# A change to a kernel

A Trainium2 kernel in raw Bass. Each change is traced through the code before it is run; then its result is given, and at the end why.

## The inputs

From the reference program:

~~~python
D_MODEL = 1024
BATCH = 1
SEQ = 256
DEPTH = 2
DEC_BATCH = 8
DEC_SEQ = 4
PAST_LEN = 2048
PAGE_SIZE = 128
N_A_LAYERS = DEPTH // 2
N_B_LAYERS = DEPTH - N_A_LAYERS
N_DENSE = (DEPTH + 1) // 2
N_MOE = DEPTH // 2
CONV_CH = D_MODEL
CONV_W = 31
HEAD_DIM = 64
N_HEADS = D_MODEL // HEAD_DIM
N_KV_HEADS = 4
GROUP = N_HEADS // N_KV_HEADS
WINDOW = 128
BLOCK = WINDOW
NUM_BUCKETS = 32
MAX_DISTANCE = 128
D_FF = 2816
N_EXPERTS = 8
TOP_K = 2
D_FF_EXPERT = 3584
EPS = 1e-6
kernel_name = 'yoco_conformer_swa_sink_moe_step'
_drawn_inputs = setup_inputs
def setup_inputs(seed: int = 0) -> dict:
    key = jax.random.key(seed)
    ks = iter(jax.random.split(key, 40))
    def nrm(shape, scale):
        return jax.random.normal(next(ks), shape, jnp.float32) * scale
    def gain(shape):
        return 1.0 + nrm(shape, 0.02)
    HD = N_HEADS * HEAD_DIM
    return {
        'x_prompt': nrm((BATCH, SEQ, D_MODEL), 1.0),
        'x_sample': nrm((DEC_BATCH, DEC_SEQ, D_MODEL), 1.0),
        'state_conv': nrm((N_A_LAYERS, DEC_BATCH, CONV_W - 1, CONV_CH), 0.5),
        'cache_k_win': nrm((DEC_BATCH, WINDOW, N_KV_HEADS, HEAD_DIM), 1.0),
        'cache_v_win': nrm((DEC_BATCH, WINDOW, N_KV_HEADS, HEAD_DIM), 1.0),
        'g_conv_norm': gain((N_A_LAYERS, D_MODEL)),
        'w_pw1': nrm((N_A_LAYERS, D_MODEL, 2 * CONV_CH), D_MODEL ** -0.5),
        'b_pw1': nrm((N_A_LAYERS, 2 * CONV_CH), 0.02),
        'w_dw': nrm((N_A_LAYERS, CONV_W, CONV_CH), CONV_W ** -0.5),
        'b_dw': nrm((N_A_LAYERS, CONV_CH), 0.02),
        'g_ln': gain((N_A_LAYERS, CONV_CH)),
        'b_ln': nrm((N_A_LAYERS, CONV_CH), 0.02),
        'w_pw2': nrm((N_A_LAYERS, CONV_CH, D_MODEL), CONV_CH ** -0.5),
        'b_pw2': nrm((N_A_LAYERS, D_MODEL), 0.02),
        'g_kv_norm': gain((D_MODEL,)),
        'w_kv': nrm((D_MODEL, 2 * N_KV_HEADS * HEAD_DIM), D_MODEL ** -0.5),
        'g_k_norm': gain((HEAD_DIM,)),
        'g_attn_norm': gain((N_B_LAYERS, D_MODEL)),
        'w_q': nrm((N_B_LAYERS, D_MODEL, HD), D_MODEL ** -0.5),
        'g_q_norm': gain((N_B_LAYERS, HEAD_DIM)),
        'sinks': nrm((N_B_LAYERS, N_HEADS), 1.0),
        'w_o': nrm((N_B_LAYERS, HD, D_MODEL), HD ** -0.5),
        'rel_bias': nrm((NUM_BUCKETS, N_HEADS), 0.5),
        'g_ffn_norm': gain((N_DENSE, D_MODEL)),
        'w_gate': nrm((N_DENSE, D_MODEL, D_FF), D_MODEL ** -0.5),
        'w_up': nrm((N_DENSE, D_MODEL, D_FF), D_MODEL ** -0.5),
        'w_down': nrm((N_DENSE, D_FF, D_MODEL), D_FF ** -0.5),
        'g_moe_norm': gain((N_MOE, D_MODEL)),
        'w_router': nrm((N_MOE, D_MODEL, N_EXPERTS), D_MODEL ** -0.5),
        'w_e_gate': nrm((N_MOE, N_EXPERTS, D_MODEL, D_FF_EXPERT), D_MODEL ** -0.5),
        'w_e_up': nrm((N_MOE, N_EXPERTS, D_MODEL, D_FF_EXPERT), D_MODEL ** -0.5),
        'w_e_down': nrm((N_MOE, N_EXPERTS, D_FF_EXPERT, D_MODEL), D_FF_EXPERT ** -0.5),
    }
def setup_inputs(seed=0):
    import zlib
    import numpy as np
    out = dict(_drawn_inputs(seed))
    spreads = {}
    factors = {'g_kv_norm': 8.09,
     'g_attn_norm': 27.073,
     'g_q_norm': 35.761,
     'sinks': 18.446,
     'g_ffn_norm': 3.633,
     'b_ln': 2.754,
     'g_moe_norm': 8.0}
    for name, (base, spread) in spreads.items():
        noise = np.random.default_rng([zlib.crc32(name.encode()), seed]).standard_normal(out[name].shape)
        drawn = base * np.exp(spread * noise) if base else spread * noise
        out[name] = __import__('jax').numpy.asarray(drawn.astype(out[name].dtype))
    for name, factor in factors.items():
        out[name] = (out[name] * factor).astype(out[name].dtype)
    return out
~~~

## The kernel

This version passes the check below. Parts that the changes do not touch are left out, as marked.

~~~python
from contextlib import ExitStack
import numpy as np
import concourse.bass as bass
from concourse import mybir
F32 = mybir.dt.float32
F32R = mybir.dt.float32r
I32 = mybir.dt.int32
ALU = mybir.AluOpType
ACT = mybir.ActivationFunctionType
AX = mybir.AxisListType
P = 128
D = 1024
KT_D = D // P
SEQ, NB, DS = 256, 8, 4
NS = NB * DS
T = SEQ + NS
TT = [(0, 128), (128, 128), (256, NS)]
CW = 31
HD, NH, NKV, GR = 64, 16, 4, 4
WIN = 128
# ... lines 21 to 23 left out
EPS = 1e-6
# ... lines 25 to 30 left out
LAND, RING = 6, 4
# ... lines 32 to 38 left out
PE_CHANNELS = [1, 3, 5, 7]
# ... lines 40 to 52 left out
U_V = U_K + 1
U_Q = U_V + 1
# ... lines 55 to 74 left out
def build(nc, io):
    with ExitStack() as ctx:
        def sb(name, shape, dt=F32, stack=ctx):
            return stack.enter_context(nc.sbuf_tensor(name, shape, dt))
        def sem(name):
            return ctx.enter_context(nc.semaphore(name))
        bank = [ctx.enter_context(nc.psum_tensor(f"bank{i}", [P, 512], F32)) for i in range(8)]
        STAT, MEAN = bank[7], bank[6]
        land = [sb(f"land{i}", [P, UNIT]) for i in range(LAND)]
        w_hi = [sb(f"w_hi{i}", [P, UNIT], F32R) for i in range(RING)]
        w_lo = [sb(f"w_lo{i}", [P, UNIT], F32R) for i in range(RING)]
# ... lines 86 to 88 left out
        sq = sb("sq", [P, 2, T])
        stats = sb("stats", [P, 2, T])
        sd, rr = stats[:, 0, :], stats[:, 1, :]
        raw = sb("raw", [P, RAW, T])
        g_q8 = sb("g_q8", [P, 1])
        phases = [0]
        def phase(*tensors):
            phases[0] += 1
            with ExitStack() as stack:
                return [sb(f"{n}_{phases[0]}", s, dt, stack) for n, s, dt in tensors]
        conv_mem = phase(("H_hi", [P, KT_D, T], F32R), ("H_lo", [P, KT_D, T], F32R),
                         ("gate_s", [P, 2, T], F32), ("Up", [P, KT_D, SEQ + CW - 1], F32),
                         ("Us", [P, KT_D, NB, DS + CW - 1], F32), ("C", [P, KT_D, T], F32),
                         ("win", [P, NB, DS, CW], F32), ("odd", [P, SEQ], F32), ("w_dw", [P, KT_D, CW], F32),
                         ("diag", [P, len(GROUPS), TAPS, P], F32), ("relb", [NREL, NH], F32),
                         ("buckets", [NREL, RLEN], F32), ("rb", [NH, RLEN], F32))
        H_hi, H_lo, gate_s, Up, Us, C, win, odd, w_dw, diag, relb, buckets, rb = conv_mem
        _, _, gate_f, A_hi, A_lo = phase(
            ("H_hi", [P, KT_D, T], F32R), ("H_lo", [P, KT_D, T], F32R), ("gate_f", [P, 2, T], F32),
            ("A_hi", [P, FH + 1, T], F32R), ("A_lo", [P, FH + 1, T], F32R))
# ... lines 109 to 120 stand in the diff
        bias_c = raw_flat[:, 1024:1024 + WIN]
        bias_n = small[:, 0, 28:28 + DS]
        r_tok = small[:, 1, 28:31]
        pTc = sq[:].rearrange("p a t -> p (a t)")[:, 0:512]
        pTn = stats[:].rearrange("p a t -> p (a t)")[0:NS, 0:512]
        moe = [("d_hi0", [P, UNIT], F32R), ("d_hi1", [P, UNIT], F32R),
# ... lines 127 to 132 left out
        (d_hi0, d_hi1, d_lo0, d_lo1, oe_hi, oe_lo, pick, PT, tok, slot_row, slot_gate, next_gate, slot_of, gate_of, lg, rt,
         cmp_, top, trips, xe_hi, xe_lo, xt, silu_g, he, heT_hi, heT_lo) = phase(
            *moe, ("xe_hi", [P, D], F32R), ("xe_lo", [P, D], F32R), ("xt", [SLOTS, D], F32),
            ("silu_g", [P, CH], F32), ("he", [SLOTS, CH], F32), ("heT_hi", [P, CH], F32R), ("heT_lo", [P, CH], F32R))
        Hm, H_tok, zero_row = phase(*moe, ("Hm", [P, KT_D, T], F32), ("H_tok", [P, 3, D], F32),
# ... lines 138 to 142 left out
        def c(name):
            return con[:, CON[name][0]:CON[name][1]]
        ident = c("ident")
        router = vec[:, VEC["router"][0]:VEC["router"][1]].rearrange("p (k e) -> p k e", k=KT_D)
        landed = [sem(f"landed{i}") for i in range(LAND)]
        hi_done = sem("hi_done")
        split = sem("split")
        used = sem("used")
        d_hi_done = sem("d_hi_done")
        d_split = sem("d_split")
        d_used = sem("d_used")
        in_vec, in_con, in_rel, in_state = (sem(n) for n in ("in_vec", "in_con", "in_rel", "in_state"))
        in_x = [sem(f"in_x{i}") for i in range(4)]
        sq_ready, sq_summed, sd_ready, rr_ready = (sem(n) for n in
                                                   ("sq_ready", "sq_summed", "sd_ready", "rr_ready"))
        raw_ready, h_hi_ready = sem("raw_ready"), sem("h_hi_ready")
        h_ready = [sem("h_ready_even"), sem("h_ready_odd")]
        dve_seq = sem("dve_seq")
        rel_sum, rb_ready, rb_stored = sem("rel_sum"), sem("rb_ready"), sem("rb_stored")
        sig_ready, u_ready, up_zero = sem("sig_ready"), sem("u_ready"), sem("up_zero")
        diag_ready, diag_used, cv_done, cp_ready = (sem(n) for n in ("diag_ready", "diag_used", "cv_done", "cp_ready"))
        in_dw, cs_ready = (sem(n) for n in ("in_dw", "cs_ready"))
        c_ready, mean_ready, xc_ready, ln_ready = (
            sem(n) for n in ("c_ready", "mean_ready", "xc_ready", "ln_ready"))
        pw2_done, x_conv = sem("pw2_done"), sem("x_conv")
        g_scaled, silu_ready, a_raw, a_hi_ready, a_ready = (
            sem(n) for n in ("g_scaled", "silu_ready", "a_raw", "a_hi_ready", "a_ready"))
        down_done, x_ffn = sem("down_done"), sem("x_ffn")
        kq_done, kq_sq, kq_ms, kq_sd, kq_ready = (
            sem(n) for n in ("kq_done", "kq_sq", "kq_ms", "kq_sd", "kq_ready"))
        v_done, v_ready, in_kc, in_vc = sem("v_done"), sem("v_ready"), sem("in_kc"), sem("in_vc")
        in_bias = [sem("in_bias0"), sem("in_bias1")]
        sc_done, s_ready, nm_ready, es_arg, p_ready, pn_ready = (
            sem(n) for n in ("sc_done", "s_ready", "nm_ready", "es_arg", "p_ready", "pn_ready"))
# ... lines 177 to 182 stand in the diff
        hm_ready, lg_done, lg_ready, htok_done, htok_ready, ex_ready, sel_ready, pos_done, route_ready = (
            sem(n) for n in ("hm_ready", "lg_done", "lg_ready", "htok_done", "htok_ready", "ex_ready",
                             "sel_ready", "pos_done", "route_ready"))
        h_stored, rt_inverse, htok_scaled, rows_placed, rows_ready, gates_ready, xt_ready, oe_hi_ready, zero_made, pick_zero, zero_stored, rows_seen, gate_kept = (
            sem(n) for n in ("h_stored", "rt_inverse", "htok_scaled", "rows_placed", "rows_ready", "gates_ready",
                             "xt_ready", "oe_hi_ready", "zero_made", "pick_zero",
                             "zero_stored", "rows_seen", "gate_kept"))
        P_ready, gathered, xe_hi_ready, xe_ready, PT_done, PT_ready = (
            sem(n) for n in ("P_ready", "gathered", "xe_hi_ready", "xe_ready", "PT_done", "PT_ready"))
        esilu_ready, he_ready, heT_done, heT_hi_ready, heT_ready = (
            sem(n) for n in ("esilu_ready", "he_ready", "heT_done", "heT_hi_ready", "heT_ready"))
        oe_ready, y_done, y_added = (
            sem(n) for n in ("oe_ready", "y_done", "y_added"))
        stored, conv_stored, kv_stored = sem("stored"), sem("conv_stored"), sem("kv_stored")
# ... lines 197 to 200 left out
        owner = [i for i in range(len(STEPS)) for _ in range(TURNS[i + 1] - TURNS[i])]
        OUT_STEPS = [i for i, _step in enumerate(STEPS) if _step is None or _step[0] % 2 == 1]
        FIRST_UNITS = [(0, 0), (0, 1), (1, 0), (1, 1)]
        def sample_out(rows, ng, i):
            return bank[6][rows, 256 * ng:256 * ng + 256].rearrange("p (b i g t) -> p i g b t", b=NB, i=2, g=GR)[:, i]
        def sample_rows(dst, rows, ng):
            return dst[rows, GR * ng:GR * ng + GR, SEQ:T].rearrange("p g (b t) -> p g b t", b=NB)
# ... lines 208 to 210 left out
        def probs(s):
            w = (STEPS[s][1] + 1) * P
            if P_HOME[s] == 2:
                return P3[:, :, 0:w]
            return S[:, P_HOME[s], 0:GR * w].rearrange("p (g s) -> p g s", g=GR)
# ... lines 216 to 222 left out
        def _(sp):
# ... lines 224 to 260 left out
        def _(pe):
# ... lines 262 to 387 left out
            for t in range(2):
# ... lines 389 to 392 left out
                last.then_inc(kq_done, 1)
            pe.wait_ge(kq_done, 2)
            pe.sem_inc(used, 1)
            def head_mean(i):
                pe.wait_ge(kq_sq, i + 1)
                if i >= 2:
                    pe.wait_ge(kq_sd, i - 1)
                pe.matmul(bank[4 + i % 2][:, 0:T], c("mean_head"), sq[:, i % 2, :], start=True,
                          stop=True).then_inc(kq_ms, 1)
            pe.wait_ge(split, U_V + 1)
            for i, (t0, nt) in enumerate(TT):
                for k in range(KT_D):
                    a = k * 256
                    last = mm3(bank[2 + i // 2][0:nt, 256 * (i % 2):256 * (i % 2) + 256],
                               H(k, t0, t0 + nt), (w_hi[U_V % RING][:, a:a + 256], w_lo[U_V % RING][:, a:a + 256]),
                               k == 0, k == KT_D - 1)
                if i < 2:
                    head_mean(i)
            last.then_inc(v_done, 1)
            pe.wait_ge(v_done, 1)
            pe.sem_inc(used, 1)
            pe.wait_ge(rr_ready, 4)
# ... lines 415 to 420 stand in the diff
                pe.wait_ge(kq_copied, t + 1 if t < 2 else max(2, t - 1))
                if t == 2:
                    pe.wait_ge(v_ready, 1)
                for k in range(KT_D):
                    if t == 0:
                        wait_h(4, k)
                    last = mm3(bank[t % 4][:, 0:T], wblock(n, KT_D * (t % 2) + k), G(k),
                               k == 0, k == KT_D - 1)
                last.then_inc(kq_done, 1)
                if t % 2:
# ... lines 431 to 443 stand in the diff
                        pair, half = divmod(b, 2)
                        at = (WIN + NS) * (pair % 2)
                        out = bank[2 * (s % 2) + pair // 2][64 * half:64 * half + 64, :]
                        for ng in range(2):
                            pe.matmul(out[:, at:at + WIN], QZ[:, ng, b, :], KC[:, ng, b, 0:WIN],
                                      start=(ng == 0), stop=(ng == 1))
                        for ng in range(2):
                            last = pe.matmul(out[:, at + WIN:at + WIN + NS], QZ[:, ng, b, :], K[:, ng, SEQ:T],
                                             start=(ng == 0), stop=(ng == 1))
# ... lines 453 to 455 left out
                ng, i = divmod(n, 2)
                rows = slice(HD * i, HD * i + HD)
                for g in range(GR):
                    q = Q[rows, GR * ng + g, P * b:P * b + P]
                    if b == 0:
                        last = pe.matmul(bank[2 * (s % 2)][:, P * g:P * g + P], q, K[rows, ng, 0:P],
                                         start=True, stop=True)
                    else:
                        last = pe.matmul(bank[2 * (s % 2) + g // 2][:, 2 * P * (g % 2):2 * P * (g % 2) + 2 * P],
                                         q, K[rows, ng, 0:2 * P], start=True, stop=True)
# ... lines 466 to 472 stand in the diff
                for m in range(TURNS[s], TURNS[s + 1]):
                    kb = m - TURNS[s]
                    if m >= 2:
                        pe.wait_ge(pT_ready, m - 1)
                    for g in range(GR):
                        out = bank[4 + m % 2][:, P * g:P * g + P]
                        if STEPS[s] is None:
                            src = SS[:, g, 0:WIN] if kb == 0 else SS[:, g, WIN:WIN + NS]
                            last = pe.transpose(out if kb == 0 else out[0:NS, :], src, ident)
                        else:
                            last = pe.transpose(out, probs(s)[:, g, P * kb:P * kb + P], ident)
                    last.then_inc(pT_done, 1)
            def attend(s):
                if STEPS[s] is None:
# ... lines 487 to 489 left out
                    for ng in range(2):
                        out = bank[6][:, 256 * ng:256 * ng + 256]
                        pe.matmul(out, V[0:NS, 2, P * ng:P * ng + P],
                                  pTn.rearrange("p (b n r) -> p b n r", b=NB, n=2)[:, :, ng, :], start=True, stop=False)
                        for b in range(NB):
                            a = 64 * b + 32 * ng
                            last = pe.matmul(out[:, 32 * b:32 * b + 32], VC[:, b, P * ng:P * ng + P],
                                             pTc[:, a:a + 32], start=False, stop=(b == NB - 1))
                    last.then_inc(pv_done, 1)
# ... lines 499 to 504 stand in the diff
                    m = TURNS[s] + kb
                    pe.wait_ge(pT_ready, m + 1)
                    last = pe.matmul(bank[6 + b][HD * i:HD * i + HD, :], V[:, kb, HD * n:HD * n + HD],
# ... lines 508 to 514 stand in the diff
                if s + 2 < len(STEPS):
                    scores(s + 2)
                if s >= 1:
                    attend(s - 1)
                turn_probs(s)
            attend(len(STEPS) - 1)
            def route_sums(k):
# ... lines 522 to 526 left out
                for i, (t0, nt) in enumerate(TT):
                    last = pe.matmul(STAT[0:nt, i:i + 1], sq[:, k % 2, t0:t0 + nt], c("mean_d")[:, 0:1],
# ... lines 529 to 666 left out
        def _(act):
# ... lines 668 to 670 left out
            def hi_to(m):
                nonlocal n_hi
                while n_hi < min(m, DENSE):
                    n = n_hi
                    act.wait_ge(landed[n % LAND], 16 * (n // LAND + 1))
                    if n >= RING:
                        act.wait_ge(used, n - RING + 1)
                    cols = DOWN_LAST * P if n in (U_DOWN[0] + DOWN_UNITS - 1, U_DOWN[1] + DOWN_UNITS - 1) else UNIT
                    act.copy(w_hi[n % RING][:, 0:cols], land[n % LAND][:, 0:cols]).then_inc(hi_done, 1)
                    n_hi += 1
            def square(q, src, k):
                if KT_D * q + k >= 2:
                    act.wait_ge(sq_summed, KT_D * q + k - 1)
                act.activation(sq[:, k % 2, :], src[:, k, :], ACT.Square).then_inc(sq_ready, 1)
            def root(q):
                act.wait_ge(sq_summed, KT_D * (q + 1))
                act.activation(sd[:], STAT[:, 0:T], ACT.Sqrt, bias=c("eps")).then_inc(sd_ready, 1)
            def h_hi(a, k, dst):
                m = h_number(a, k)
                act.wait_ge(raw_ready, m + 1)
                act.copy(dst[:, k, :], raw[:, m % RAW, :]).then_inc(h_hi_ready, 1)
# ... lines 692 to 700 left out
            def diagonals(m, g):
                if m >= 1:
                    act.wait_ge(diag_used, len(GROUPS) * (m - 1) + g + 1)
                for w in GROUPS[g]:
                    act.activation(diag[:, g, w - GROUPS[g][0], :], ident, ACT.Identity,
                                   scale=w_dw[:, PE_CHANNELS[m], w:w + 1]).then_inc(diag_ready, 1)
            def conv_out(m):
                act.wait_ge(cv_done, m + 1)
                act.activation(C[:, PE_CHANNELS[m], 0:SEQ], bank[4 + m % 2][:, 0:SEQ], ACT.Identity,
                               bias=v("b_dw", PE_CHANNELS[m])).then_inc(cp_ready, 1)
# ... lines 711 to 714 left out
            for j in range(KT_D):
# ... lines 716 to 719 left out
                act.activation(gate_s[:, j % 2, :], bank[2 * (j % 2) + 1][:, 0:T], ACT.Sigmoid,
                               bias=v("b_g", j)).then_inc(sig_ready, 1)
# ... lines 722 to 734 left out
            for k in range(KT_D):
# ... lines 736 to 738 left out
                act.activation(raw[:, m % RAW, :], C[:, k, :], ACT.Silu, bias=v("b_ln", k)).then_inc(raw_ready, 1)
# ... lines 740 to 771 left out
            act.dma_start(KC[:], io["kc"]).then_inc(in_kc, 16)
            act.dma_start(VC[:], io["vc"]).then_inc(in_vc, 16)
            hi_to(U_K + RING)
            def head_copy(i):
                act.wait_ge(kq_done, i + 1)
                act.copy(K[:, i, :] if i < 2 else Q[:, i - 2, :], bank[i if i < 2 else (i - 2) % 4][:, 0:T]).then_inc(kq_copied, 1)
            def head_square(i):
                src = K[:, i, :] if i < 2 else Q[:, i - 2, :]
                act.wait_ge(kq_scaled, i + 1)
                if i >= 2:
                    act.wait_ge(kq_ms, i - 1)
                act.activation(sq[:, i % 2, :], src, ACT.Square).then_inc(kq_sq, 1)
            def head_root(i):
                act.wait_ge(kq_ms, i + 1)
                if i >= 2:
                    act.wait_ge(kq_ready, i - 1)
                act.activation(raw[:, 2 + i % 2, :], bank[4 + i % 2][:, 0:T], ACT.Sqrt, bias=c("eps")).then_inc(kq_sd, 1)
            head_copy(0)
            head_copy(1)
            head_square(0)
            head_square(1)
            act.wait_ge(h_ready[0], 5 * KT_D // 2)
            act.wait_ge(h_ready[1], 5 * KT_D // 2)
            head_root(0)
            head_root(1)
            act.wait_ge(rt_done, 1)
            act.copy(r_tok[:, 0:2], bank[6][:, 0:2])
            act.copy(r_tok[0:NS, 2:3], bank[6][0:NS, 2:3]).then_inc(rt_ready, 1)
            act.wait_ge(rt_ready, 1)
            for i, (t0, nt) in enumerate(TT):
                last = act.activation(V[0:nt, i, :], bank[2 + i // 2][0:nt, 256 * (i % 2):256 * (i % 2) + 256],
# ... lines 803 to 819 stand in the diff
                for g in range(GR):
                    if STEPS[s] is None:
                        part = SS[:, g, :]
                    else:
                        part = probs(s)[:, g, :]
                    act.activation(part, part, ACT.Exp, bias=sm[:, 4 + g:5 + g], accum_out=sm[:, 8 + g:9 + g])
                act.wait_ge(es_arg, s + 1)
                act.activation(sm[:, 16:20], sm[:, 12:16], ACT.Exp).then_inc(p_ready, 1)
                if STEPS[s] in ((0, 1), (1, 1)):
                    n = STEPS[s][0]
                    act.wait_ge(s_ready, s + 1)
                    act.dma_start(bias[:, n], toeplitz(GR * (n + 2), GR, P, P - 1, 2 * P)).then_inc(in_bias[n], 16)
            def o_hi(s):
                act.wait_ge(pv_done, s + 1)
                if STEPS[s] is None:
                    for ng in range(2):
                        for i in range(2):
                            rows = slice(HD * i, HD * i + HD)
                            last = act.copy(sample_rows(H_hi, rows, ng), sample_out(rows, ng, i))
                else:
                    n, b = STEPS[s]
                    ng = n // 2
                    last = act.copy(H_hi[:, GR * ng:GR * ng + GR, P * b:P * b + P],
                                    bank[6 + b][:, :].rearrange("p (g q) -> p g q", g=GR))
# ... lines 844 to 846 left out
            for s in range(len(STEPS)):
# ... lines 848 to 851 left out
                for m in range(TURNS[s], TURNS[s + 1]):
                    act.wait_ge(pT_done, m + 1)
                    if m >= 2:
                        act.wait_ge(pv_done, owner[m - 2] + 1)
                    if STEPS[s] is not None:
                        act.copy(pT[:, m % 2, :], bank[4 + m % 2][:, :]).then_inc(pT_ready, 1)
                    elif m == TURNS[s]:
                        act.copy(pTc, bank[4 + m % 2][:, :]).then_inc(pT_ready, 1)
# ... lines 860 to 866 stand in the diff
                            act.dma_start(dst[64 * two:64 * two + 64, :],
                                          bass.AP(tensor=io["rel_rows"].tensor, offset=first,
                                                  ap=[[per_head, NH], [RLEN - 1, DS], [1, cols]])).then_inc(in_bias_s, 16)
            o_hi(len(STEPS) - 1)
            def expert_hi(trip, ch, j):
                u = 3 * ch + j
                act.wait_ge(landed[(DENSE + u) % LAND], trip * (16 * UPE // LAND) + 16 * ((DENSE + u) // LAND + 1))
                if j < 2:
                    n = DENSE + 2 * ch + j
                    act.wait_ge(used, trip * (2 * NCH) + n - RING + 1)
                    act.copy(w_hi[n % RING][:], land[(DENSE + u) % LAND][:]).then_inc(hi_done, 1)
# ... lines 878 to 880 left out
            def h_tok(h):
# ... lines 882 to 886 left out
                for i, (t0, nt) in enumerate(TT):
                    if h == 0:
                        act.copy(H_tok[0:nt, i, 0:512], bank[4 + i][0:nt, :]).then_inc(htok_ready, 1)
                    else:
                        act.activation(H_tok[0:nt, i, 512:1024], bank[4 + i][0:nt, :], ACT.Identity,
                                       scale=rt[0:nt, i:i + 1]).then_inc(htok_ready, 1)
# ... lines 893 to 900 left out
            act.activation(rt[:], STAT[:, 0:3], ACT.Sqrt, bias=c("eps")).then_inc(sd_ready, 1)
# ... lines 902 to 922 left out
            with act.Fori(0, n_trips) as trip:
# ... lines 924 to 954 left out
                for h in range(2):
                    act.activation(oe_hi[:, 512 * h:512 * h + 512], bank[2 + h][:, :], ACT.Identity,
                                   scale=slot_gate[:, 0:1]).then_inc(oe_hi_ready, 1)
# ... lines 958 to 960 left out
        def _(dve):
            count = [0]
            def seq(ins):
                count[0] += 1
                ins.then_inc(dve_seq, 1)
                dve.wait_ge(dve_seq, count[0])
            n_lo = 0
            def lo_to(m):
                nonlocal n_lo
                while n_lo < min(m, DENSE):
                    n = n_lo
                    cols = DOWN_LAST * P if n in (U_DOWN[0] + DOWN_UNITS - 1, U_DOWN[1] + DOWN_UNITS - 1) else UNIT
                    dve.wait_ge(hi_done, n + 1)
                    dve.tensor_tensor(w_lo[n % RING][:, 0:cols], land[n % LAND][:, 0:cols],
                                      w_hi[n % RING][:, 0:cols].bitcast(F32), ALU.subtract).then_inc(split, 1)
                    n_lo += 1
            def inverse_root(q):
                dve.wait_ge(sd_ready, q + 1)
                dve.reciprocal(rr[:], sd[:]).then_inc(rr_ready, 1)
# ... lines 980 to 985 left out
            def gained(a, gain, k):
                m = h_number(a, k)
                dve.wait_ge(h_ready[m % 2], m // 2 - 1)
                dve.tensor_scalar(raw[:, m % RAW, :], X[:, k, :], v(gain, k), None, ALU.mult).then_inc(raw_ready, 1)
# ... lines 990 to 995 left out
            for k in range(KT_D):
# ... lines 997 to 999 left out
                dve.scalar_tensor_tensor(out=raw[:, m % RAW, :], in0=X[:, k, :], scalar=v("g_conv", k), in1=rr[:],
                                         op0=ALU.mult, op1=ALU.mult).then_inc(raw_ready, 1)
# ... lines 1002 to 1006 left out
            def tap(j, w):
# ... lines 1008 to 1016 left out
                else:
                    dve.wait_ge(dve_seq, tap_done[w % 2])
                    ins = dve.scalar_tensor_tensor(out=acc, in0=x, scalar=w_dw[:, j, w:w + 1], in1=acc,
# ... lines 1020 to 1023 left out
                if w == CW - 1:
                    dve.wait_ge(dve_seq, count[0])
                    dve.tensor_tensor(C[:, j, 0:SEQ], C[:, j, 0:SEQ], odd[:], ALU.add).then_inc(c_ready, 1)
            def sample_conv(j):
# ... lines 1028 to 1035 left out
                dve.tensor_scalar(out, out, v("b_dw", j), None, ALU.add).then_inc(cs_ready, 1)
# ... lines 1037 to 1039 left out
            for j in range(KT_D):
# ... lines 1041 to 1047 left out
                dve.scalar_tensor_tensor(out=Up[:, j, CW - 1:CW - 1 + SEQ], in0=bank[2 * (j % 2)][:, 0:SEQ],
                                         scalar=v("b_a", j), in1=gate_s[:, j % 2, 0:SEQ],
                                         op0=ALU.add, op1=ALU.mult).then_inc(u_ready, 1)
# ... lines 1051 to 1070 left out
            for k in range(KT_D):
                dve.scalar_tensor_tensor(out=C[:, k, :], in0=C[:, k, :], scalar=v("g_ln", k), in1=rr[:],
                                         op0=ALU.mult, op1=ALU.mult).then_inc(ln_ready, 1)
            for k in range(1, KT_D, 2):
                h_lo_odd(1, k, H_hi, H_lo)
            for d in range(KT_D):
                dve.wait_ge(pw2_done, d + 1)
                dve.scalar_tensor_tensor(out=X[:, d, :], in0=bank[d % 4][:, 0:T], scalar=v("b_pw2", d),
                                         in1=X[:, d, :], op0=ALU.add, op1=ALU.add).then_inc(x_conv, 1)
# ... lines 1080 to 1088 left out
            for half in range(2):
                for i in range(FH):
# ... lines 1091 to 1094 left out
                    dve.tensor_tensor(gate_f[:, f % 2, :], bank[2 * (f % 2)][:, 0:T], rr[:],
                                      ALU.mult).then_inc(g_scaled, 1)
# ... lines 1097 to 1104 left out
                    dve.tensor_tensor(raw[:, f % RAW, :], gate_f[:, f % 2, :], bank[2 * (f % 2) + 1][:, 0:T],
                                      ALU.mult).then_inc(a_raw, 1)
                for d in range(KT_D):
# ... lines 1108 to 1112 left out
                    dve.tensor_tensor(X[:, d, :], sd[:], X[:, d, :], ALU.add).then_inc(x_ffn, 1)
                    if half == 1:
# ... lines 1115 to 1119 left out
                        if d >= 1:
                            h_lo_odd(4, d - 1, G_hi, G_lo)
                if half == 0:
                    lo_to(U_GU[1] + 3)
            h_lo_odd(4, KT_D - 1, G_hi, G_lo)
            inverse_root(3)
            lo_to(U_K + RING)
            def head_norm(i, out, gain):
                dve.wait_ge(kq_sd, i + 1)
                seq(dve.reciprocal(raw[:, i % 2, :], raw[:, 2 + i % 2, :]))
                dve.scalar_tensor_tensor(out=out, in0=out, scalar=gain, in1=raw[:, i % 2, :],
                                         op0=ALU.mult, op1=ALU.mult).then_inc(kq_ready, 1)
            dve.wait_ge(h_ready[0], 5 * KT_D // 2)
            dve.wait_ge(h_ready[1], 5 * KT_D // 2)
            head_norm(0, K[:, 0, :], v("g_k"))
            head_norm(1, K[:, 1, :], v("g_k"))
            lo_to(U_V + RING)
            dve.wait_ge(in_kc, 16)
# ... lines 1138 to 1147 stand in the diff
                if STEPS[s] is None:
                    dve.wait_ge(in_bias_s, 64)
                    own = c("own_new").rearrange("p (a b t) -> p a b t", a=4, b=NB)
                    seq(dve.tensor_tensor(bias_o[:], own, bias_n.unsqueeze(1).unsqueeze(1).to_broadcast([P, 4, NB, DS]), ALU.add))
                    for h in range(2):
                        src = bank[2 * (s % 2) + h][:, 0:2 * (WIN + NS)].rearrange("p (a s) -> p a s", a=2)
                        dve.tensor_tensor(SS[:, 2 * h:2 * h + 2, 0:WIN], src[:, :, 0:WIN],
                                          bias_c.unsqueeze(1).to_broadcast([P, 2, WIN]), ALU.add)
                        last = dve.tensor_tensor(SS[:, 2 * h:2 * h + 2, WIN:WIN + NS], src[:, :, WIN:WIN + NS],
                                                 bias_o[:, 2 * h:2 * h + 2].rearrange("p a b t -> p a (b t)"), ALU.add)
                    last.then_inc(s_ready, 1)
                    dve.wait_ge(s_ready, s + 1)
                    seq(dve.tensor_reduce(sm[:, 0:4], SS[:], AX.X, ALU.max))
                    seq(dve.tensor_scalar(sm[:, 0:4], sm[:, 0:4], v("sink_row"), None, ALU.max))
                    dve.tensor_scalar(sm[:, 4:8], sm[:, 0:4], -1.0, None, ALU.mult).then_inc(nm_ready, 1)
                    dve.wait_ge(nm_ready, s + 1)
                    dve.tensor_scalar(sm[:, 12:16], sm[:, 4:8], v("sink_row"), None, ALU.add).then_inc(es_arg, 1)
                    return
                n, b = STEPS[s]
                w = (b + 1) * P
# ... lines 1168 to 1178 stand in the diff
                                      AX.X, ALU.max))
                seq(dve.tensor_tensor(sm[:, 0:4], sm[:, 0:4], v("sinks", GR * n, GR), ALU.max))
                dve.tensor_scalar(sm[:, 4:8], sm[:, 0:4], -1.0, None, ALU.mult).then_inc(nm_ready, 1)
                dve.tensor_tensor(sm[:, 12:16], v("sinks", GR * n, GR), sm[:, 0:4],
                                  ALU.subtract).then_inc(es_arg, 1)
            def normalise(s):
                sm = small[:, s % 2, :]
                dve.wait_ge(p_ready, s + 1)
                seq(dve.tensor_tensor(sm[:, 20:24], sm[:, 8:12], sm[:, 16:20], ALU.add))
                seq(dve.reciprocal(sm[:, 20:24], sm[:, 20:24]))
                for g in range(GR):
                    if STEPS[s] is None:
                        part = SS[:, g, :]
                    else:
                        part = probs(s)[:, g, :]
                    last = dve.tensor_scalar(part, part, sm[:, 20 + g:21 + g], None, ALU.mult)
                last.then_inc(pn_ready, 1)
            def o_lo(s):
                dve.wait_ge(o_hi_ready, OUT_STEPS.index(s) + 1)
                if STEPS[s] is None:
                    for ng in range(2):
                        for i in range(2):
                            rows = slice(HD * i, HD * i + HD)
                            last = dve.tensor_tensor(sample_rows(H_lo, rows, ng), sample_out(rows, ng, i),
                                                     sample_rows(H_hi, rows, ng).bitcast(F32), ALU.subtract)
                else:
                    n, b = STEPS[s]
                    ng = n // 2
                    last = dve.tensor_tensor(H_lo[:, GR * ng:GR * ng + GR, P * b:P * b + P],
                                             bank[6 + b][:, :].rearrange("p (g q) -> p g q", g=GR),
                                             H_hi[:, GR * ng:GR * ng + GR, P * b:P * b + P].bitcast(F32),
                                             ALU.subtract)
                last.then_inc(o_ready, 1)
            soft_args(0)
            for s in range(len(STEPS)):
                if s + 1 < len(STEPS):
# ... lines 1215 to 1221 stand in the diff
            lo_to(DENSE)
            def expert_lo(trip, ch, j):
                n, slot = DENSE + 2 * ch + j, (DENSE + 3 * ch + j) % LAND
                dve.wait_ge(hi_done, trip * (2 * NCH) + n + 1)
                dve.tensor_tensor(w_lo[n % RING][:], land[slot][:], w_hi[n % RING][:].bitcast(F32),
# ... lines 1227 to 1233 left out
            seq(dve.tensor_reduce(top[:, 13:14], c("before"), AX.X, ALU.add))
            for i, (t0, nt) in enumerate(TT):
                dve.tensor_scalar(tok[:, i, 0:1], top[:, 13:14], float(T - t0 - (P - 1)), None, ALU.add)
            for d in range(KT_D):
                dve.wait_ge(wo_done, d + 1)
                dve.tensor_tensor(X[:, d, :], bank[d % 4][:, 0:T], X[:, d, :], ALU.add).then_inc(x_attn, 1)
                dve.wait_ge(x_attn, d + 1)
                dve.tensor_scalar(Hm[:, d, :], X[:, d, :], v("g_moe", d), None, ALU.mult).then_inc(hm_ready, 1)
# ... lines 1242 to 1245 left out
            dve.reciprocal(rt[:], rt[:]).then_inc(rt_inverse, 1)
# ... lines 1247 to 1282 left out
            def slot_row_of(n, src):
                dve.wait_ge(rows_placed, n)
                dve.tensor_copy(next_gate[:], src[:, 1:2]).then_inc(gate_kept, 1)
                dve.tensor_scalar(slot_row[:], src[:, 0:1], -1.0, float(T), ALU.mult, ALU.add).then_inc(rows_ready, 1)
# ... lines 1287 to 1302 left out
            def add_back(trip, k, src=bank[7]):
                dve.wait_ge(y_done, trip * KT_D + k + 1)
                dve.tensor_tensor(X[:, k, :], src[:, 0:T], X[:, k, :], ALU.add).then_inc(y_added, 1)
# ... lines 1306 to 1310 left out
            def gated(trip, ch):
                dve.wait_ge(esilu_ready, trip * NCH + ch + 1)
                dve.tensor_tensor(he[:], silu_g[:], bank[ch % 2][:, CH:2 * CH], ALU.mult).then_inc(he_ready, 1)
# ... lines 1314 to 1319 left out
            with dve.Fori(0, n_trips) as trip:
# ... lines 1321 to 1354 left out
                for h in range(2):
                    dve.wait_ge(oe_hi_ready, trip * 2 + h + 1)
                    dve.scalar_tensor_tensor(out=oe_lo[:, 512 * h:512 * h + 512], in0=bank[2 + h][:, :],
                                             scalar=slot_gate[:, 0:1], in1=oe_hi[:, 512 * h:512 * h + 512].bitcast(F32),
                                             op0=ALU.mult, op1=ALU.subtract).then_inc(oe_ready, 1)
# ... lines 1360 to 1367 left out
        def _(pool):
# ... lines 1369 to 1381 left out
            pool.dma_start(bass.AP(tensor=io["rel_rows"].tensor, offset=0,
                                   ap=[[per_head, NH], [RLEN, P], [1, RLEN]]),
                           rb[:].unsqueeze(1).to_broadcast([NH, P, RLEN])).then_inc(rb_stored, 16)
            pool.wait_ge(u_ready, KT_D)
            pool.dma_start(io["conv_p"], Up[:, :, SEQ:SEQ + CW - 1]).then_inc(conv_stored, 16)
            pool.dma_start(io["conv_s"], Us[:]).then_inc(conv_stored, 16)
            h_lo_even(1, range(0, KT_D, 2), H_hi, H_lo)
            h_lo_even(2, range(0, KT_D, 2), G_hi, G_lo)
            for f in range(FT):
                pool.wait_ge(a_hi_ready, f + 1)
                pool.tensor_tensor(A_lo[:, f % (FH + 1), :], raw[:, f % RAW, :],
                                   A_hi[:, f % (FH + 1), :].bitcast(F32), ALU.subtract).then_inc(a_ready, 1)
# ... lines 1394 to 1412 stand in the diff
            pool.dma_start(io["k_p"], K[:, :, P:2 * P]).then_inc(kv_stored, 16)
            pool.dma_start(io["k_s"], KC[:]).then_inc(kv_stored, 16)
            pool.dma_start(io["v_p"], V[:, 1, :]).then_inc(kv_stored, 16)
            pool.dma_start(bass.AP(tensor=io["v_s"].tensor, offset=(WIN - DS) * 256,
                                   ap=[[WIN * 256, NB], [256, DS], [1, 256]]), V[0:NS, 2, :]).then_inc(kv_stored, 16)
# ... lines 1418 to 1426 left out
            for i, (t0, nt) in enumerate(TT):
                pool.wait_ge(htok_ready, i + 1)
                pool.tensor_scalar(H_tok[0:nt, i, 0:512], H_tok[0:nt, i, 0:512], rt[0:nt, i:i + 1], None,
                                   ALU.mult).then_inc(htok_scaled, 1)
# ... lines 1431 to 1542 left out
~~~

## The check

Each version is built for the chip and then run in the instruction-level simulator with its race detector on. The run must end, and the outputs must be finite and agree with the reference within bounds. A version can fail by a data race, a semaphore race, a deadlock, NaN or inf, wrong values, a read of memory that it has not written, or a refusal by the build. The simulator fills memory that was never written with NaN and refuses most reads of bytes that still belong to an earlier tile. The race detector takes semaphore waits and drains, with what follows from them, as order. Queue order serves between TensorE's matmuls and transposes, except in the row-tile case below; on another engine it does not order a compute instruction's write after an earlier compute instruction's read, whatever the distance. It also counts as data races, when nothing orders them, two engines on one PSUM bank and 32-partition quadrant, reads included; two matmuls from different row tiles of one tiling mode into one bank and quadrant; and two Pool instructions in which different Q7 cores both read or both write the same 16 partitions, the cores being counted from each operand's start partition. A wait on an engine's compute instruction covers its earlier compute instructions. Most reads of SBUF or PSUM bytes last written under another tensor's name are refused, padding included.

## Change 1, to the kernel above

~~~diff
--- before.py
+++ after.py
@@ -109,12 +109,13 @@
         attn = [("H_hi", [P, KT_D, T], F32R), ("H_lo", [P, KT_D, T], F32R),
                 ("Q", [P, KT_D, T], F32), ("K", [P, 2, T], F32), ("V", [P, 3, 256], F32),
                 ("KC", [P, 2, NB, WIN + DS], F32), ("VC", [WIN, NB, 256], F32),
-                ("small", [P, 2, 32], F32)]
-        _, _, Q, K, V, KC, VC, small, G_hi, G_lo = phase(
+                ("small", [P, 2, 32], F32), ("q_scale", [P, 2, 2, 2 * GR], F32), ("q_scale_s", [P, KT_D, NS], F32),
+                ("eps_tok", [P, 2], F32), ("eps_col", [P, NS], F32)]
+        _, _, Q, K, V, KC, VC, small, q_scale, q_scale_s, eps_tok, eps_col, G_hi, G_lo = phase(
             *attn, ("G_hi", [P, KT_D, T], F32R), ("G_lo", [P, KT_D, T], F32R))
         bias, S, pT, SS, bias_o = phase(
             *attn, ("bias", [P, 2, GR, 2 * P], F32), ("S", [P, 2, GR * 2 * P], F32),
-            ("pT", [P, 2, 512], F32), ("SS", [P, 4, WIN + NS], F32), ("bias_o", [P, 4, NB, DS], F32))[8:]
+            ("pT", [P, 2, 512], F32), ("SS", [P, 4, WIN + NS], F32), ("bias_o", [P, 4, NB, DS], F32))[12:]
         P3 = phase(("H_hi", [P, KT_D, T], F32R), ("heads_done", [P, GR, T], F32), ("P3", [P, GR, T], F32))[2]
         raw_flat = raw[:].rearrange("p a t -> p (a t)")
         QZ = raw_flat[:, 0:16 * 64].rearrange("p (n b r) -> p n b r", n=2, b=NB)
@@ -177,6 +178,8 @@
         pT_done, pT_ready, pv_done, o_hi_ready, o_ready = (
             sem(n) for n in ("pT_done", "pT_ready", "pv_done", "o_hi_ready", "o_ready"))
         kq_copied = sem("kq_copied")
+        eps_ready, q_ms, q_root, qs_sum, qs_root, qs_ready = (
+            sem(n) for n in ("eps_ready", "q_ms", "q_root", "qs_sum", "qs_root", "qs_ready"))
         qz_zero, kq_scaled, rt_done, rt_ready = (sem(n) for n in ("qz_zero", "kq_scaled", "rt_done", "rt_ready"))
         qz_ready, kc_ready, in_bias_s = sem("qz_ready"), sem("kc_ready"), sem("in_bias_s")
         wo_done, x_attn = sem("wo_done"), sem("x_attn")
@@ -415,6 +418,16 @@
             for i, (t0, nt) in enumerate(TT):
                 last = pe.matmul(bank[6][0:nt, i:i + 1], rr[:, t0:t0 + nt], c("mean_head")[:, 0:1], start=True, stop=True)
             last.then_inc(rt_done, 1)
+            def query_means(t):
+                ng, g = divmod(t, GR)
+                pe.wait_ge(kq_sq, 2 + t + 1)
+                if t == 0:
+                    pe.wait_ge(rt_ready, 1)
+                for b in range(2):
+                    pe.matmul(bank[6 + ng][:, 2 * GR * b + 2 * g:2 * GR * b + 2 * g + 2], sq[:, t % 2, P * b:P * b + P],
+                              c("mean_head")[:, 0:P:HD], start=True, stop=True)
+                pe.matmul(bank[6 + ng][:, 64 + NS * g:64 + NS * g + NS], c("mean_head"), sq[:, t % 2, SEQ:T],
+                          start=True, stop=True).then_inc(q_ms, 1)
             for t in range(KT_D):
                 n = U_Q + t // 2
                 pe.wait_ge(split, n + 1)
@@ -431,13 +444,11 @@
                     pe.wait_ge(kq_done, 2 + t + 1)
                     pe.sem_inc(used, 1)
                 if t >= 1:
-                    head_mean(2 + t - 1)
-            head_mean(2 + KT_D - 1)
+                    query_means(t - 1)
+            query_means(KT_D - 1)
             def scores(s):
                 if s >= 2:
                     pe.wait_ge(s_ready, s - 1)
-                if s == 4:
-                    pe.wait_ge(kq_ready, 2 + KT_D)
                 if STEPS[s] is None:
                     pe.wait_ge(qz_ready, 1)
                     for b in range(NB):
@@ -466,7 +477,7 @@
                 last.then_inc(sc_done, 1)
             def turn_probs(s):
                 if s == 0:
-                    pe.wait_ge(kq_sd, 2 + KT_D)
+                    pe.wait_ge(kq_sd, 2)
                     for _ in range(FILL):
                         pe.matmul(bank[4][:, 0:256], ident, con[:, 0:256], start=True, stop=True)
                 pe.wait_ge(pn_ready, s + 1)
@@ -499,6 +510,9 @@
                     return
                 n, b = STEPS[s]
                 i = n % 2
+                if s < 2:
+                    pe.wait_ge(q_root, 4)
+                    pe.wait_ge(qs_sum, 2)
                 if n == 2:
                     pe.wait_ge(o_ready, 3 if b == 0 else 2)
                 for kb in range(b + 1):
@@ -508,7 +522,7 @@
                                      pT[:, m % 2, :], start=(kb == 0), stop=(kb == b))
                 last.then_inc(pv_done, 1)
             pe.wait_ge(kq_copied, 2 + KT_D)
-            pe.wait_ge(kq_ready, 2 + GR)
+            pe.wait_ge(kq_ready, 2)
             scores(0)
             scores(1)
             for s in range(len(STEPS)):
@@ -803,17 +817,29 @@
                                       ACT.Identity, scale=r_tok[0:nt, i:i + 1])
             last.then_inc(v_ready, 1)
             hi_to(U_V + RING)
+            def query_copy(t):
+                act.wait_ge(kq_done, 2 + t + 1)
+                if t < 2:
+                    act.wait_ge(kq_ms, t + 1)
+                else:
+                    act.wait_ge(q_ms, t - 1)
+                act.activation(sq[:, t % 2, :], bank[t % 4][:, 0:T], ACT.Square).then_inc(kq_sq, 1)
+                act.activation(Q[:, t, :], bank[t % 4][:, 0:T], ACT.Identity, scale=g_q8[:, 0:1]).then_inc(kq_copied, 1)
             for t in range(KT_D):
-                head_copy(2 + t)
-                if t >= 1:
-                    head_root(2 + t - 1)
-                head_square(2 + t)
+                query_copy(t)
                 if t < KT_D - 2:
                     hi_to(U_Q + t // 2 + RING)
             act.wait_ge(rb_stored, 16)
             for n in range(2):
                 act.dma_start(bias[:, n], toeplitz(GR * n, GR, P, P - 1, 2 * P)).then_inc(in_bias[n], 16)
-            head_root(2 + KT_D - 1)
+            act.wait_ge(q_ms, KT_D)
+            act.wait_ge(eps_ready, 2)
+            for ng in range(2):
+                for b in range(2):
+                    act.activation(q_scale[:, b, ng, :], bank[6 + ng][:, 2 * GR * b:2 * GR * b + 2 * GR], ACT.Sqrt,
+                                   bias=eps_tok[:, b:b + 1]).then_inc(q_root, 1)
+            act.wait_ge(qs_sum, 2)
+            act.activation(q_scale_s[:], q_scale_s[:], ACT.Sqrt).then_inc(qs_root, 1)
             def exps(s):
                 sm = small[:, s % 2, :]
                 act.wait_ge(nm_ready, s + 1)
@@ -860,7 +886,7 @@
                     else:
                         act.copy(pTn, bank[4 + m % 2][0:NS, :]).then_inc(pT_ready, 1)
                 if s == 0:
-                    act.wait_ge(kq_ready, 2 + KT_D)
+                    act.wait_ge(kq_ready, 2)
                     per_head = P * RLEN
                     for two in range(2):
                         for dst, first, cols in ((bias_c, P - 1, WIN), (bias_n, 2 * P - 1, DS)):
@@ -1138,10 +1164,21 @@
             dve.wait_ge(kq_ready, 2)
             dve.tensor_copy(KC[:, :, :, WIN:WIN + DS],
                             K[:, :, SEQ:T].rearrange("p n (b t) -> p n b t", b=NB)).then_inc(kc_ready, 1)
-            for t in range(KT_D - 1):
-                head_norm(2 + t, Q[:, t, :], g_q8[:])
-                if t < KT_D - 2:
-                    lo_to(U_Q + t // 2 + RING)
+            dve.wait_ge(rt_ready, 1)
+            seq(dve.reciprocal(eps_tok[:], r_tok[:, 0:2]))
+            dve.scalar_tensor_tensor(out=eps_tok[:], in0=eps_tok[:], scalar=EPS, in1=eps_tok[:],
+                                     op0=ALU.mult, op1=ALU.mult).then_inc(eps_ready, 1)
+            dve.scalar_tensor_tensor(out=eps_col[:], in0=sd[:, SEQ:T], scalar=EPS, in1=sd[:, SEQ:T],
+                                     op0=ALU.mult, op1=ALU.mult).then_inc(eps_ready, 1)
+            lo_to(U_Q + (KT_D - 3) // 2 + RING)
+            dve.wait_ge(eps_ready, 2)
+            for ng in range(2):
+                dve.wait_ge(q_ms, KT_D)
+                dve.tensor_tensor(q_scale_s[:, GR * ng:GR * ng + GR, :],
+                                  bank[6 + ng][:, 64:64 + GR * NS].rearrange("p (g t) -> p g t", g=GR),
+                                  eps_col[:].unsqueeze(1).to_broadcast([P, GR, NS]), ALU.add).then_inc(qs_sum, 1)
+            dve.wait_ge(q_root, 4)
+            seq(dve.reciprocal(q_scale[:], q_scale[:]))
             def soft_args(s):
                 sm = small[:, s % 2, :]
                 dve.wait_ge(sc_done, s + 1)
@@ -1168,11 +1205,12 @@
                 dve.wait_ge(in_bias[n % 2], 16 * (n // 2 + 1))
                 if P_HOME[s] in P_HOME[:s]:
                     dve.wait_ge(pT_done, TURNS[max(q for q in range(s) if P_HOME[q] == P_HOME[s]) + 1])
-                for h in range(b + 1):
-                    gs = GR // (b + 1)
-                    last = dve.tensor_tensor(probs(s)[:, gs * h:gs * h + gs, :],
-                                             bank[2 * (s % 2) + h][:, :].rearrange("p (g s) -> p g s", g=gs),
-                                             bias[:, n % 2, gs * h:gs * h + gs, 2 * P - w:2 * P], ALU.add)
+                ng, i = divmod(n, 2)
+                for g in range(GR):
+                    h, a = divmod(g * w, 512)
+                    last = dve.scalar_tensor_tensor(out=probs(s)[:, g, :], in0=bank[2 * (s % 2) + h][:, a:a + w],
+                                                    scalar=q_scale[:, b, ng, 2 * g + i:2 * g + i + 1],
+                                                    in1=bias[:, n % 2, g, 2 * P - w:2 * P], op0=ALU.mult, op1=ALU.add)
                 last.then_inc(s_ready, 1)
                 dve.wait_ge(s_ready, s + 1)
                 seq(dve.tensor_reduce(sm[:, 0:4], probs(s),
@@ -1215,7 +1253,8 @@
                     soft_args(s + 1)
                 normalise(s)
                 if s == 0:
-                    head_norm(2 + KT_D - 1, Q[:, KT_D - 1, :], g_q8[:])
+                    dve.wait_ge(qs_root, 1)
+                    dve.reciprocal(q_scale_s[:], q_scale_s[:]).then_inc(qs_ready, 1)
                 if s - 1 in OUT_STEPS:
                     o_lo(s - 1)
             o_lo(len(STEPS) - 1)
@@ -1394,19 +1433,21 @@
             h_lo_even(3, range(KT_D), H_hi, H_lo)
             pool.dma_start(io["v_s"][:, 0:WIN - DS, :].rearrange("b s n -> s b n"), io["vc"][DS:WIN, :, :]).then_inc(kv_stored, 16)
             pool.wait_ge(rr_ready, 4)
-            for i in range(2 + KT_D):
-                dst = K[:, i, :] if i < 2 else Q[:, i - 2, :]
+            for i in range(2):
                 pool.wait_ge(kq_copied, i + 1)
-                pool.tensor_tensor(dst, dst, rr[:], ALU.mult).then_inc(kq_scaled, 1)
-            pool.wait_ge(kq_ready, 2 + KT_D)
+                pool.tensor_tensor(K[:, i, :], K[:, i, :], rr[:], ALU.mult).then_inc(kq_scaled, 1)
+            pool.wait_ge(kq_ready, 2)
             pool.memset(QZ, 0.0).then_inc(qz_zero, 1)
             pool.wait_ge(qz_zero, 1)
+            pool.wait_ge(qs_ready, 1)
             for ng in range(2):
                 for i in range(2):
                     rows = slice(HD * i, HD * i + HD)
                     a = (2 * ng + i) * GR * DS
-                    last = pool.tensor_copy(QZ[rows, ng, :, a:a + GR * DS].rearrange("p b (g t) -> p b g t", g=GR),
-                                            sample_rows(Q, rows, ng).rearrange("p g b t -> p b g t"))
+                    last = pool.tensor_tensor(QZ[rows, ng, :, a:a + GR * DS].rearrange("p b (g t) -> p b g t", g=GR),
+                                              sample_rows(Q, rows, ng).rearrange("p g b t -> p b g t"),
+                                              q_scale_s[rows, GR * ng:GR * ng + GR, :].rearrange(
+                                                  "p g (b t) -> p b g t", b=NB), ALU.mult)
             last.then_inc(qz_ready, 1)
             pool.wait_ge(kc_ready, 1)
             pool.wait_ge(v_ready, 1)
~~~

### Trace

1. The hunks in order.
   - Phase lists: adds `q_scale` [P,2,2,8], `q_scale_s` [P,8,32], `eps_tok` [P,2], `eps_col` [P,32], and the slice `[8:]` becomes `[12:]`.
   - Semaphores: adds `eps_ready, q_ms, q_root, qs_sum, qs_root, qs_ready`.
   - PE: `query_means` writes banks 6 and 7 from `sq`; calls to `head_mean` for Q go, as does the `kq_ready` wait at s == 4.
   - `turn_probs` waits on `kq_sd` 2; `attend` for s < 2 waits on `q_root` 4 and `qs_sum` 2; the wait before `scores(0)` becomes `kq_ready` 2.
   - ACT: `query_copy` squares and copies from banks 0 to 3; Sqrt of banks 6 and 7 into `q_scale`; Sqrt in place of `q_scale_s`; the DMA wait becomes `kq_ready` 2.
   - DVE: `eps_tok`, `eps_col`, the sums into `q_scale_s` from banks 6 and 7, reciprocals, and scaled score evacuation.
   - Pool: scales only K; QZ is made by a multiply with `q_scale_s`.

2. Phase lists. The four tensors add 128 + 1024 + 8 + 128 = 1288 bytes per partition. `attn` had eight entries and now has twelve, so `[12:]` again begins at `bias`. In the first phase call, twelve names plus `G_hi, G_lo` match fourteen targets. Both phases use the same `attn`, so the new tensors sit at one address in each. The total cannot be formed from the printed lines.

3. The algebra. The old Q was q·rr, then divided by sqrt(mean(q²)·rr² + eps). Dividing through by rr gives q / sqrt(mean(q²) + eps/rr²). `eps_tok` is EPS·(1/r_tok)², and `eps_col` is EPS·sd², with `rr` the reciprocal of `sd`. The gain stays in `Q` through `scale=g_q8[:, 0:1]`, while the square is of the ungained bank. For head n = 2·ng + i, the column `2 * g + i` matches the two columns taken by `c("mean_head")[:, 0:P:HD]` at offset 8b + 2g. The values agree.

4. `query_means` by trips. t = 0 waits on `kq_sq` 3 and `rt_ready` 1, then writes bank 6 columns 0:2, 8:10 and 64:96. t = 3 reaches columns 6:8, 14:16 and 160:192. t = 4 starts bank 7. t = 7 raises `q_ms` to 8. Does the start flag destroy earlier columns? The Trainium skill's PSUM page says that only bits are cleared and data stays, and no group here accumulates over several matmuls. Bank 6's earlier r_tok reads are on ACT before `rt_ready`, so they are ordered.

5. Does the `sq` ring hold? `query_copy(0)` waits on `kq_ms` 1 and (1) on `kq_ms` 2; t = 2 waits on `q_ms` 1, the read of slot 0 at t = 0; t = 7 waits on `q_ms` 6, the read of t = 5. PE at loop trip 2 needs `kq_copied` 2, already given by K, and `query_means(0)` at trip 1 needs `rt_ready` 1, raised before the Q loop on ACT, and `kq_sq` 3, which `query_copy(0)` raises after `kq_done` 3 from trip 0 and `kq_ms` 1, so no cycle forms there. PE at t = 4 waits on `kq_copied` 3, which is the copy of Q tile 0 out of bank 0, and the Square precedes it on ACT. That closes the banks 0 to 3.

6. Now ACT's readers of banks 6 and 7. ACT waits with `act.wait_ge(q_ms, KT_D)` and `act.wait_ge(eps_ready, 2)`, then issues four Sqrt: bank 6 columns 0:8, bank 6 columns 8:16, bank 7 columns 0:8, bank 7 columns 8:16, each on 128 partitions, each incrementing `q_root`. Only after all four does it reach `act.wait_ge(qs_sum, 2)`.

7. DVE's readers of the same banks. DVE waits with `dve.wait_ge(eps_ready, 2)`, its own increments, and in the loop `dve.wait_ge(q_ms, KT_D)`. Then ng = 0 reads `bank[6][:, 64:192]` and ng = 1 reads `bank[7][:, 64:192]`, also on 128 partitions. `dve.wait_ge(q_root, 4)` stands after both.
   Is any edge present between the two sets? From ACT to DVE: `q_root` is waited for only after the DVE reads, and `lo_to` waits on `hi_done`, whose increments come from ACT copies ahead of these Sqrt. From DVE to ACT: `eps_ready` comes before the DVE bank reads, and `qs_sum` is waited for after ACT's reads. Both engines are released by the same two conditions, `q_ms` at 8 and `eps_ready` at 2.
   So ACT's bank 6 read and DVE's bank 6 read are unordered, and the same holds for bank 7. The columns differ, but the PSUM page states that ScalarE and VectorE on one bank and quadrant collide even for reads at disjoint columns, and the check counts reads. This is a data race.

8. PE `attend`. The waits `q_root` 4 and `qs_sum` 2 come before bank 6 or 7 is overwritten for s = 0 and s = 1, so those writes are ordered after both readers. `turn_probs` loses the wait on later `kq_sd`, but bank 4's last Sqrt reader is among the two K roots, which `kq_sd` 2 covers.

9. `q_scale` and `q_scale_s`. ACT's four writes precede DVE's reciprocal through `q_root` 4, and `seq` holds the DVE reads in `soft_args`. `q_scale_s` passes DVE to ACT by `qs_sum` 2, ACT to DVE by `qs_root` 1, DVE to Pool by `qs_ready` 1. Every byte of [P,8,32] is written before these. `eps_tok` in place is held by `seq`, and its readers by `eps_ready`.

10. QZ and the bias overlay on `raw`. The remaining users of raw slots 0 to 3 in this stage are the two K norms, and `kq_ready` 2 follows them on DVE. Pool's multiply takes SBUF operands only. The score evacuation has one PSUM tensor input, a [P,1] scalar and an SBUF input, which is legal. For b = 1, g = 3: g·w = 768, h = 1, a = 256, matching the PE layout. The line that first writes `g_q8` is left out.

11. Weighing. Values, sequencing and waits elsewhere hold on the printed lines. The unordered ACT and DVE reads of banks 6 and 7 exist on every schedule, since no semaphore joins them, and they come before the attention steps. The forecast is a data race reported on a PSUM bank shared by two engines.

Verdict before the run: it fails with a data race (chance of passing: 4 in 100).

### Result

The version failed with a data race.

~~~text
PsumBankConflict: PSUM bank conflict (core 0): Activation READ(bank6) and the earlier DVE READ(bank6) both use PSUM bank 6, partitions 0-31, and nothing orders them: the earlier instruction is DVE instruction #390 and engine Activation is only synchronized with DVE instructions through #387.
Prior Instruction I-7776 : DVE TensorTensor wait:S[q_ms]>=8 out=[dt.float32@q_scale_s_3_set:[[256, 128], [1, 128]]] in=[dt.float32@bank6_set+64:[[512, 128], [1, 128]], dt.float32@eps_col_3_set:[[32, 128], [0, 4], [1, 32]]] op=AluOpType.add  update:S[qs_sum]++1
Current Instruction I-6363 : ACT Activation wait:S[eps_ready]>=2 out=[dt.float32@q_scale_3_set:[[32, 128], [1, 8]]] in=[dt.float32@bank6_set:[[512, 128], [1, 8]], dt.float32@eps_tok_3_set:[[2, 128], [1, 1]], 1, 0] func=ActivationFunctionType.Sqrt  update:S[q_root]++1
~~~

## Trying a fix

Trace steps 6 and 7 found this. DVE #390 is the `qs_sum` add reading bank 6; the Activation is a Sqrt into `q_scale`, synchronized with DVE only through #387. Bank 7 repeats the slip. The existing `q_root` 4 wait must precede both sums; waiting on `qs_sum` instead would hold ACT.

~~~diff
--- before.py
+++ after.py
@@ -1173,4 +1173,5 @@
             lo_to(U_Q + (KT_D - 3) // 2 + RING)
             dve.wait_ge(eps_ready, 2)
+            dve.wait_ge(q_root, 4)
             for ng in range(2):
                 dve.wait_ge(q_ms, KT_D)
@@ -1178,5 +1179,4 @@
                                   bank[6 + ng][:, 64:64 + GR * NS].rearrange("p (g t) -> p g t", g=GR),
                                   eps_col[:].unsqueeze(1).to_broadcast([P, GR, NS]), ALU.add).then_inc(qs_sum, 1)
-            dve.wait_ge(q_root, 4)
             seq(dve.reciprocal(q_scale[:], q_scale[:]))
             def soft_args(s):
~~~

All four ACT reads of banks 6 and 7 now end before DVE's two sums. No cycle forms: the Sqrts need `q_ms` 8 and `eps_ready` 2, and DVE has supplied its increments and `lo_to` splits before it waits. ACT waits for `qs_sum` only after its fourth `q_root`. The remaining risk is a fault hidden behind the first, for instance around `g_q8`, whose write is left out, or in the `QZ` overlay; the printed waits cover the rest. Chance of passing: 82 in 100.

The patched version passed the check.

The message and the passing run confirm that the order between the reads of bank 6 was missing; for bank 7 the same follows from the printed waits, and the patch orders both banks at once. The passing run also shows that `g_q8` and `QZ` hid no second fault in the simulator; the patched version was not run on a chip. It cures the fault. "must precede both sums" is too strong: bank 6's sum needs `q_root` 2, bank 7's needs 4. An in-loop wait for `2 * (ng + 1)`, which was not run, would leave bank 6's sum free to overlap bank 7's roots, which the patch gives up.

## Why change 1 failed

The PSUM page of the Trainium skill reports ScalarE read against VectorE read, disjoint columns included, as a collision on trn2 that gives wrong data. On a chip the values read can be wrong if the two overlap in time (not run). Before the change, ACT alone read the query means, in banks 4 and 5, and DVE took the roots from `raw`.

The trace in hindsight. The right cause was reached. Step 7 decided it, by searching for an edge in both directions. The message shows the bank 6 half; the bank 7 half is not named. The 1288 bytes, the columns up to 192 and the `q_ms` 6 at t = 7 recount correctly.

Step 2 left the space total open; the build went through, so that doubt is settled. Step 10 left the first write of `g_q8` open; the patched version passing settles it in the simulator, along with the values of step 3. No second fault showed.

To carry over. When a change makes two of TensorE, ScalarE and VectorE access one PSUM bank and quadrant, reads against reads included, check that waits order the two accesses, directly or through another engine; two readers that only wait on the same producer's semaphore are not ordered by it, and disjoint columns do not help.
